# A change to a kernel

A Trainium2 kernel in Tile. Each change is traced through the code before it is run; then its result is given, and at the end why.

## The inputs

From the reference program:

~~~python
D_MODEL = 2048
BATCH = 1
SEQ = 256
DEPTH = 1
GRID_W = 64
CTX_LEN = 256
D_CONV = 2048
CONV_WIDTH = 31
D_RNN = 2048
RNN_BLOCKS = 16
RNN_BW = D_RNN // RNN_BLOCKS
SHORT_CONV = 4
LRU_C = 8.0
EPS = 1e-6
SPLITS = [D_CONV, 2 * D_CONV, 3 * D_CONV, 3 * D_CONV + D_RNN, 3 * D_CONV + 2 * D_RNN,
          3 * D_CONV + 2 * D_RNN + D_MODEL]
D_IN = 3 * D_CONV + 2 * D_RNN + 2 * D_MODEL
RX0 = 3 * D_CONV
RX1 = RX0 + D_RNN
kernel_name = "hybrid_conformer_rglru_dit_block"
_drawn_inputs = setup_inputs
def setup_inputs(seed: int = 0) -> dict:
    key = jax.random.key(seed)
    ks = jax.random.split(key, 24)
    f32 = jnp.float32
    nrm = lambda k, shape, s: jax.random.normal(k, shape, f32) * s
    a0 = jax.random.uniform(ks[20], (DEPTH, 2, D_RNN), f32, 0.9, 0.999)
    s0 = a0 ** (1.0 / LRU_C)
    return {
        "x": nrm(ks[0], (BATCH, SEQ, D_MODEL), 1.0),
        "c": nrm(ks[1], (BATCH, D_MODEL), 1.0),
        "ctx": nrm(ks[2], (BATCH, CTX_LEN, D_MODEL), 1.0),
        "c_ctx": nrm(ks[3], (D_MODEL,), 1.0),
        "w_ada": nrm(ks[4], (DEPTH, D_MODEL, 3 * D_MODEL), 0.5 * D_MODEL ** -0.5),
        "b_ada": nrm(ks[5], (DEPTH, 3 * D_MODEL), 0.01),
        "norm_g": 1.0 + nrm(ks[6], (DEPTH, D_MODEL), 0.05),
        "w_in": nrm(ks[7], (DEPTH, D_MODEL, D_IN), D_MODEL ** -0.5),
        "b_in": nrm(ks[8], (DEPTH, D_IN), 0.01),
        "conv_dw": nrm(ks[9], (DEPTH, CONV_WIDTH, D_CONV), CONV_WIDTH ** -0.5),
        "conv_dw_b": nrm(ks[10], (DEPTH, D_CONV), 0.01),
        "conv_ln_g": 1.0 + nrm(ks[11], (DEPTH, D_CONV), 0.05),
        "conv_ln_b": nrm(ks[12], (DEPTH, D_CONV), 0.01),
        "w_conv_out": nrm(ks[13], (DEPTH, D_CONV, D_MODEL), D_CONV ** -0.5),
        "rnn_conv": nrm(ks[14], (DEPTH, 2, SHORT_CONV, D_RNN), SHORT_CONV ** -0.5),
        "rnn_conv_b": nrm(ks[15], (DEPTH, 2, D_RNN), 0.01),
        "rnn_w_r": nrm(ks[16], (DEPTH, 2, RNN_BLOCKS, RNN_BW, RNN_BW), RNN_BW ** -0.5),
        "rnn_b_r": nrm(ks[17], (DEPTH, 2, D_RNN), 0.01),
        "rnn_w_i": nrm(ks[18], (DEPTH, 2, RNN_BLOCKS, RNN_BW, RNN_BW), RNN_BW ** -0.5),
        "rnn_b_i": nrm(ks[19], (DEPTH, 2, D_RNN), 0.01),
        "rnn_lam": jnp.log(s0) - jnp.log1p(-s0),
        "w_rnn_out": nrm(ks[21], (DEPTH, D_RNN, D_MODEL), D_RNN ** -0.5),
        "w_o": nrm(ks[22], (DEPTH, D_MODEL, D_MODEL), D_MODEL ** -0.5),
        "final_g": 1.0 + nrm(ks[23], (D_MODEL,), 0.05),
    }
def setup_inputs(seed=0):
    import zlib
    import numpy as np
    out = dict(_drawn_inputs(seed))
    spreads = {}
    factors = {'b_ada': 4.516,
     'norm_g': 3.827,
     'b_in': 6.527,
     'conv_dw_b': 8.0,
     'conv_ln_g': 8.0,
     'conv_ln_b': 61.501,
     'rnn_conv_b': 7.09,
     'rnn_b_r': 64.0,
     'rnn_b_i': 51.813}
    for name, (base, spread) in spreads.items():
        noise = np.random.default_rng([zlib.crc32(name.encode()), seed]).standard_normal(out[name].shape)
        drawn = base * np.exp(spread * noise) if base else spread * noise
        out[name] = __import__('jax').numpy.asarray(drawn.astype(out[name].dtype))
    for name, factor in factors.items():
        out[name] = (out[name] * factor).astype(out[name].dtype)
    return out
~~~

## The kernel

This version passes the check below.

~~~python
from collections import deque
from contextlib import ExitStack
import concourse.bass as bass
import concourse.tile as tile
from concourse import mybir
from concourse._compat import with_exitstack
F32 = mybir.dt.float32
F32R = mybir.dt.float32r
AF = mybir.ActivationFunctionType
ALU = mybir.AluOpType
PSUM = bass.MemoryType.PSUM
ADD, MUL, SUB = ALU.add, ALU.mult, ALU.subtract
P = 128
KT = 16
T = 256
GW = 64
CW = 31
NEARLY = 7
XRB = 4
EPS = 1e-6
BUD_XR, BUD_ZR, BUD_R, BUD, BUD_LN = 8.5, 2.8, 3.0, 3.0, 2.6
HSB = 2
SG = 4
BA, BG, BZC, BXR, BZR, BGC, BGR = 0, 16, 32, 48, 64, 80, 96
_PCOLS = {}
_n = 0
for _name, _w in (("b_in", 112), ("b_ada", 96), ("norm_g", 32), ("dw", KT * CW), ("dwb", KT), ("lng", KT),
                  ("lnb", KT), ("rconv", 2 * 4 * KT), ("rcb", 2 * KT), ("br", 2 * KT), ("bi", 2 * KT),
                  ("lam", 2 * KT), ("ident", P), ("sel", 2), ("cc", 2 * KT)):
    _PCOLS[_name] = (_n, _w)
    _n += _w
NPAR = _n
OUT = (2, P, 2048)
XZ = []
for _m in range(KT):
    if NEARLY + _m < KT:
        XZ.append(BXR + NEARLY + _m)
    XZ.append(BZR + _m)
def block_order():
    seq = [("in", b) for b in XZ]
    for m in range(KT):
        seq += [("in", BA + m), ("in", BG + m)]
    seq += [("in", BZC + m) for m in range(KT)]
    seq += [("in", BGR + m) for m in range(KT)]
    seq += [("rnn", m) for m in range(KT)]
    seq += [("in", BGC + m) for m in range(KT)]
    seq += [("conv", m) for m in range(KT)]
    seq += [("o", m) for m in range(KT)]
    return seq
@with_exitstack
def block_kernel(ctx, tc, xcat, xtok, fgrow, par, wada, wearly, wall, wgate, out):
    nc = tc.nc
    V, A, PE, SP = nc.vector, nc.scalar, nc.tensor, nc.sync
    const = ctx.enter_context(tc.tile_pool(name="const", bufs=1))
    wraw_p = ctx.enter_context(tc.tile_pool(name="wraw", bufs=4))
    whl_p = ctx.enter_context(tc.tile_pool(name="whl", bufs=4))
    ps = ctx.enter_context(tc.tile_pool(name="ps", bufs=NEARLY, space=PSUM))
    def psum(name):
        return ps.tile([P, 512], F32, tag="b", name=name)
    pt = const.tile([P, NPAR], F32, name="pt")
    SP.dma_start(out=pt, in_=par)
    def pc(name, i, n=1):
        a, w = _PCOLS[name]
        return pt[:, a + i:a + i + n]
    def pall(name):
        a, w = _PCOLS[name]
        return pt[:, a:a + w]
    ones = const.tile([P, P], F32, name="ones")
    V.memset(ones, 1.0 / 2048.0)
    sel4 = const.tile([P, P], F32, name="sel4")
    V.memset(sel4, 0.0)
    for q in range(4):
        V.memset(sel4[32 * q:32 * q + 1, :], 1.0)
    epst = const.tile([P, 1], F32, name="epst")
    V.memset(epst, EPS)
    csil = const.tile([P, KT, 32], F32, name="csil")
    V.memset(csil, 0.0)
    A.activation(out=csil[:, :, 0:2], in_=pall("cc").rearrange("p (k v) -> p k v", v=2), func=AF.Silu)
    sh2 = const.tile([P, KT, 2], F32, name="sh2")
    sc2 = const.tile([P, KT, 2], F32, name="sc2")
    gth = const.tile([P, KT], F32, name="gth")
    hbin = const.tile([P, 112], F32, name="hbin")
    V.tensor_scalar(out=hbin, in0=pall("b_in"), scalar1=0.5, scalar2=None, op0=MUL)
    hdw = pall("dw")
    V.tensor_scalar(out=hdw, in0=hdw, scalar1=0.5, scalar2=None, op0=MUL)
    hbr = const.tile([P, 2 * KT], F32, name="hbr")
    V.tensor_scalar(out=hbr, in0=pall("br"), scalar1=0.5, scalar2=None, op0=MUL)
    hbi = const.tile([P, 2 * KT], F32, name="hbi")
    V.tensor_scalar(out=hbi, in0=pall("bi"), scalar1=0.5, scalar2=None, op0=MUL)
    m4sp = const.tile([P, 2 * KT], F32, name="m4sp")
    p2sp = const.tile([P, 2 * KT], F32, name="p2sp")
    sp_a = const.tile([P, 2 * KT], F32, name="sp_a")
    sp_b = const.tile([P, 2 * KT], F32, name="sp_b")
    sp_c = const.tile([P, 2 * KT], F32, name="sp_c")
    def softplus():
        lam = pall("lam")
        A.activation(out=sp_a, in_=lam, func=AF.Abs)
        A.activation(out=sp_a, in_=sp_a, func=AF.Exp, scale=-1.0)
        V.tensor_scalar(out=sp_b, in0=sp_a, scalar1=2.0, scalar2=None, op0=ADD)
        V.reciprocal(out=sp_b, in_=sp_b)
        V.tensor_tensor(out=sp_a, in0=sp_a, in1=sp_b, op=MUL)
        V.tensor_tensor(out=sp_b, in0=sp_a, in1=sp_a, op=MUL)
        V.tensor_scalar(out=sp_c, in0=sp_b, scalar1=1.0 / 17, scalar2=1.0 / 15, op0=MUL, op1=ADD)
        for d in (13, 11, 9, 7, 5, 3, 1):
            V.tensor_tensor(out=sp_c, in0=sp_c, in1=sp_b, op=MUL)
            V.tensor_scalar(out=sp_c, in0=sp_c, scalar1=1.0 / d, scalar2=None, op0=ADD)
        V.tensor_tensor(out=sp_c, in0=sp_c, in1=sp_a, op=MUL)
        V.tensor_scalar(out=sp_a, in0=lam, scalar1=-1.0, scalar2=0.0, op0=MUL, op1=ALU.max)
        V.scalar_tensor_tensor(out=sp_c, in0=sp_c, scalar=2.0, in1=sp_a, op0=MUL, op1=ADD)
        V.tensor_scalar(out=m4sp, in0=sp_c, scalar1=-4.0, scalar2=None, op0=MUL)
        V.tensor_scalar(out=p2sp, in0=sp_c, scalar1=2.0, scalar2=None, op0=MUL)
    xh = const.tile([P, KT, 2, T], F32R, name="xh")
    xl = const.tile([P, KT, 2, T], F32R, name="xl")
    hbuf = const.tile([P, KT, T], F32, name="hbuf")
    def split(hi, lo, src):
        A.activation(out=hi, in_=src, func=AF.Copy)
        V.tensor_tensor(out=lo, in0=src, in1=hi.bitcast(F32), op=SUB)
    def load(src, n=1024):
        raw = wraw_p.tile([P, 1024], F32, tag="raw", name="raw")
        SP.dma_start(out=raw[:, :n], in_=src)
        return raw
    def wsplit_hi(raw):
        hi = whl_p.tile([P, 1024], F32R, tag="whi", name="whi")
        A.activation(out=hi, in_=raw, func=AF.Copy)
        return hi
    def wsplit_lo(raw, hi):
        lo = whl_p.tile([P, 1024], F32R, tag="wlo", name="wlo")
        V.tensor_tensor(out=lo, in0=raw, in1=hi.bitcast(F32), op=SUB)
        return lo
    def wsplit(raw, n=1024):
        hi = whl_p.tile([P, 1024], F32R, tag="whi", name="whi")
        lo = whl_p.tile([P, 1024], F32R, tag="wlo", name="wlo")
        split(hi[:, :n], lo[:, :n], raw[:, :n])
        return hi, lo
    def rsqrt(dst, tmp, src):
        A.activation(out=dst, in_=src, func=AF.Sqrt, bias=epst)
        V.reciprocal(out=dst, in_=dst)
        V.tensor_tensor(out=tmp, in0=dst, in1=dst, op=MUL)
        V.scalar_tensor_tensor(out=tmp, in0=src, scalar=EPS, in1=tmp, op0=ADD, op1=MUL)
        V.tensor_scalar(out=tmp, in0=tmp, scalar1=-0.5, scalar2=1.5, op0=MUL, op1=ADD)
        V.tensor_tensor(out=dst, in0=dst, in1=tmp, op=MUL)
    def ada_mms(acc, raw, rnd):
        for q in range(4):
            PE.matmul(out=acc[32 * q:32 * q + 32, :], lhsT=csil[:, 4 * rnd + q, :], rhs=raw[:, T * q:T * q + T],
                      start=(rnd == 0), stop=(rnd == 3), tile_position=(0, 32 * q))
    def ada_row(acc, row_p):
        row = row_p.tile([P, T], F32, tag="row", name="row", bufs=2)
        A.activation(out=row, in_=acc, func=AF.Copy)
        return row
    def ada_sum(tp, row):
        for i in range(2):
            PE.matmul(out=tp[:, i, :], lhsT=row[:, P * i:P * i + P], rhs=pall("sel"), start=True, stop=True)
    def ada_fin(row, g):
        tp = ps0.tile([P, 2, 2], F32, tag="ada", name="tp")
        ada_sum(tp, row)
        j, grp = g % 8, g // 8
        dst = (sh2, sc2)[grp][:, 2 * j:2 * j + 2, :]
        V.tensor_tensor(out=dst, in0=tp, in1=pc("b_ada", 4 * g, 4).rearrange("p (k v) -> p k v", v=2), op=ADD)
        if grp == 1:
            V.scalar_tensor_tensor(out=dst, in0=dst, scalar=1.0,
                                   in1=pc("norm_g", 4 * j, 4).rearrange("p (k v) -> p k v", v=2),
                                   op0=ADD, op1=MUL)
    def stat_mm(acc, x, i):
        q = i % 4
        PE.matmul(out=acc[32 * q:32 * q + 32, :], lhsT=ones[:, :32], rhs=x, start=(i < 4), stop=(i >= KT - 4),
                  tile_position=(0, 32 * q))
    def stat_sum(dst, tmp, acc):
        V.tensor_copy(tmp, acc)
        tot = psum("tot")[:, :T]
        PE.matmul(out=tot, lhsT=sel4, rhs=tmp, start=True, stop=True)
        V.tensor_copy(dst, tot)
    def mm3(acc, first, last, triples):
        n = len(triples)
        for i, (w, x) in enumerate(triples):
            PE.matmul(out=acc, lhsT=w, rhs=x, start=(first and i == 0), stop=(last and i == n - 1))
    with ExitStack() as st:
        ps0 = st.enter_context(tc.tile_pool(name="ps0", bufs=1, space=PSUM))
        sp = st.enter_context(tc.tile_pool(name="start", bufs=1))
        ada_p = st.enter_context(tc.tile_pool(name="ada", bufs=8))
        row_p = st.enter_context(tc.tile_pool(name="row", bufs=2))
        xlo = hbuf.rearrange("p (k s) t -> p k (s t)", s=2)
        xhi = sp.tile([P, KT // 2, 512], F32, name="xhi")
        for i in range(4):
            SP.dma_start(out=(xlo, xhi)[i // 2][:, 4 * (i % 2):4 * (i % 2) + 4, :], in_=xcat[:, 4 * i:4 * i + 4, :])
        def xin(k):
            return (xlo, xhi)[k // 8][:, k % 8, :]
        sqs = sp.tile([P, 512], F32, name="sqs")
        rinv = sp.tile([P, 512], F32, name="rinv")
        rtmp = sp.tile([P, 512], F32, name="rtmp")
        rms = sp.tile([P, 512], F32, name="rms")
        softplus()
        ms = psum("ms")
        for k in range(KT):
            sq = row_p.tile([P, 512], F32, tag="sq", name="sq", bufs=3)
            A.activation(out=sq, in_=xin(k), func=AF.Square)
            stat_mm(ms, sq, k)
        def rms_scale():
            V.tensor_copy(sqs, ms)
            tot = ps0.tile([P, 512], F32, tag="ada", name="tot")
            PE.matmul(out=tot, lhsT=sel4, rhs=sqs, start=True, stop=True)
            V.tensor_copy(rms, tot)
            rsqrt(rinv, rtmp, rms)
        def scale(k):
            V.tensor_tensor(out=xin(k), in0=xin(k), in1=rinv, op=MUL)
        def early(j, w2):
            ks = (2 * j, 2 * j + 1)
            for s in range(2):
                for k in ks:
                    xk = xin(k)[:, T * s:T * s + T]
                    V.tensor_scalar(out=xk, in0=xk, scalar1=sc2[:, k, 1 - s:2 - s], scalar2=sh2[:, k, 1 - s:2 - s],
                                    op0=MUL, op1=ADD)
            for k in ks:
                split(xh[:, k].rearrange("p s t -> p (s t)"), xl[:, k].rearrange("p s t -> p (s t)"), xin(k))
            def products(m):
                hi, lo = w2[m // 4]
                tr3 = []
                for i, k in enumerate(ks):
                    c = 256 * (m % 4) + 128 * i
                    tr3 += [(hi[:, c:c + 128], xh[:, k]), (hi[:, c:c + 128], xl[:, k]), (lo[:, c:c + 128], xh[:, k])]
                mm3(acc0[m].rearrange("p (s t) -> p s t", s=2), j == 0, j == 7, tr3)
            return [lambda m=m: products(m) for m in range(NEARLY)]
        rms_scale()
        acc0 = [psum(f"xr{m}") for m in range(NEARLY)]
        todo = []
        cuts = ((0, 1024), (1024, 256 * NEARLY))
        for j in range(8):
            for i, g in enumerate((8 + j, j)):
                acc = ps0.tile([P, T], F32, tag="ada", name="ada")
                for rnd in range(4):
                    raw = ada_p.tile([P, 1024], F32, tag="ada", name="adaraw")
                    SP.dma_start(out=raw, in_=wada[g, rnd])
                    ada_mms(acc, raw, rnd)
                row = ada_row(acc, row_p)
                if i == 0:
                    wt = [load(wearly[j, :, a:b], b - a) for a, b in cuts]
                    w2 = [wsplit(w, b - a) for w, (a, b) in zip(wt, cuts)]
                for f in todo[:2]:
                    f()
                ada_fin(row, g)
                if i == 0:
                    for f in todo[2:3]:
                        f()
                    scale(2 * j)
                    scale(2 * j + 1)
                todo = todo[3 - i:]
            for f in todo:
                f()
            todo = early(j, w2)
    seq = block_order()
    NS = len(seq)
    raws, parts = {}, {}
    def stage_load(s):
        if s < NS:
            raws[s] = [load(wall[s, h]) for h in range(2)]
    late = []
    def stage_split(s, h):
        for k, raw, hi in late:
            parts[k] = (hi, wsplit_lo(raw, hi))
        late.clear()
        if s < NS:
            raw = raws[s][h]
            late.append(((s, h), raw, wsplit_hi(raw)))
    def block_mms(s, acc, movh, movl, half):
        hi, lo = parts.pop((s, half))
        tr3 = []
        for kk in range(8):
            k = 8 * half + kk
            w = hi[:, 128 * kk:128 * kk + 128]
            tr3 += [(w, movh(k)), (w, movl(k))]
        for kk in range(8):
            tr3 += [(lo[:, 128 * kk:128 * kk + 128], movh(8 * half + kk))]
        mm3(acc, half == 0, half == 1, tr3)
    both = (lambda k: xh[:, k], lambda k: xl[:, k])
    lat = (lambda k: xh[:, k, 1, :], lambda k: xl[:, k, 1, :])
    ctxp = (lambda k: xh[:, k, 0, :], lambda k: xl[:, k, 0, :])
    side = deque()
    carry = [0.0]
    queue = deque([[] for _ in range(8)])
    def defer(n, f):
        queue[n].append(f)
    def run_deferred():
        for f in queue.popleft():
            f()
        queue.append([])
    def run_side(budget):
        carry[0] += budget
        while side and carry[0] > 0:
            cost, f = side.popleft()
            f()
            carry[0] -= cost
        if not side:
            carry[0] = min(carry[0], 0.0)
    ph1 = ExitStack()
    rp = ph1.enter_context(tc.tile_pool(name="rnn", bufs=2))
    XR, HU = {}, {}
    emitted = [-1]
    have_h, have_z, done, held, xr_done = set(), set(), set(), [], []
    def seg(t, d):
        v = t.rearrange("p (s t) -> p s t", s=2)
        return v if d == 0 else v[:, ::-1, :]
    def tap(d, j, m):
        return pc("rconv", (d * 4 + j) * KT + m)
    def r_evac(m, acc):
        xr = XR[m] = rp.tile([P, 2, T], F32, tag="xr", name="xr", bufs=XRB)
        A.activation(out=xr, in_=acc.rearrange("p (s t) -> p s t", s=2), func=AF.Identity,
                     bias=pc("b_in", BXR + m))
        for h in (2 * m, 2 * m + 1):
            r_tick(h)
        if m == KT - 1:
            for h in range(2 * KT, 2 * KT + 3 + SG):
                r_tick(h)
    def r_first(h):
        m, d = h // 2, h % 2
        xc = rp.tile([P, 512], F32, tag="xc", name="xc", bufs=5)
        HU[h] = {"xc": xc}
        A.activation(out=seg(xc, d), in_=XR[m], func=AF.Identity, scale=tap(d, 0 if d else 3, m),
                     bias=pc("rcb", d * KT + m))
        gw = HU[h]["gw"] = rp.tile([P, 256], F32, tag="gw", name="gw", bufs=2)
        SP.dma_start(out=gw, in_=wgate[m, :, 256 * d:256 * d + 256])
    def r_tap(h, j):
        m, d = h // 2, h % 2
        xr, xc = XR[m], seg(HU[h]["xc"], d)
        if d == 0:
            o, i, w = xc[:, :, j:], xr[:, :, :T - j], tap(0, 3 - j, m)
        else:
            o, i, w = xc[:, :, :T - j], xr[:, :, j:], tap(1, j, m)
        V.scalar_tensor_tensor(out=o, in0=i, scalar=w, in1=o, op0=MUL, op1=ADD)
    def r_split_hi(h):
        u = HU[h]
        u["gh"] = rp.tile([P, 256], F32R, tag="gh", name="gh", bufs=2)
        A.activation(out=u["gh"], in_=u["gw"], func=AF.Copy)
        u["ch"] = rp.tile([P, 512], F32R, tag="ch", name="ch", bufs=2)
        A.activation(out=u["ch"], in_=u["xc"], func=AF.Copy)
    def r_split_lo(h, i):
        u = HU[h]
        if i == 0:
            u["gl"] = rp.tile([P, 256], F32R, tag="gl", name="gl", bufs=2)
            V.tensor_tensor(out=u["gl"], in0=u["gw"], in1=u["gh"].bitcast(F32), op=SUB)
        else:
            u["cl"] = rp.tile([P, 512], F32R, tag="cl", name="cl", bufs=2)
            V.tensor_tensor(out=u["cl"], in0=u["xc"], in1=u["ch"].bitcast(F32), op=SUB)
    def r_gates(h):
        m, d = h // 2, h % 2
        u = HU[h]
        gh, gl, ch, cl = u["gh"], u["gl"], u["ch"], u["cl"]
        u["tr"] = rp.tile([P, 512], F32, tag="tr", name="tr", bufs=SG + 2)
        u["ti"] = rp.tile([P, 512], F32, tag="ti", name="ti", bufs=SG + 1)
        u["a"] = rp.tile([P, 512], F32, tag="a", name="a", bufs=SG + 1)
        i = h % 2 * KT + m
        for q, dst, hb in ((0, u["tr"], hbr), (1, u["ti"], hbi)):
            acc = psum("gate")
            c = 128 * q
            mm3(acc, True, True, [(gh[:, c:c + 128], ch), (gh[:, c:c + 128], cl), (gl[:, c:c + 128], ch)])
            A.activation(out=dst, in_=acc, func=AF.Tanh, scale=0.5, bias=hb[:, i:i + 1])
        A.activation(out=u["a"], in_=u["tr"], func=AF.Exp, scale=m4sp[:, i:i + 1], bias=m4sp[:, i:i + 1])
        A.activation(out=u["tr"], in_=u["tr"], func=AF.Tanh, scale=p2sp[:, i:i + 1], bias=p2sp[:, i:i + 1])
        if h % SG == SG - 1:
            for g in range(h - SG + 1, h + 1):
                A.activation(out=HU[g]["tr"], in_=HU[g]["tr"], func=AF.Sqrt)
    def r_mul(h, i):
        u = HU[h]
        if i == 0:
            V.scalar_tensor_tensor(out=u["tr"], in0=u["a"], scalar=1.0, in1=u["tr"], op0=ADD, op1=MUL)
        elif i == 1:
            V.scalar_tensor_tensor(out=u["ti"], in0=u["ti"], scalar=1.0, in1=u["xc"], op0=ADD, op1=MUL)
        else:
            V.tensor_tensor(out=u["ti"], in0=u["ti"], in1=u["tr"], op=MUL)
    def r_scan(h):
        u = HU[h]
        r = (lambda t: t) if h % 2 == 0 else (lambda t: t[:, ::-1])
        V.tensor_tensor_scan(out=r(u["tr"]), data0=r(u["a"]), data1=r(u["ti"]), initial=0.0, op0=MUL, op1=ADD)
    def r_sum(h):
        m = h // 2
        f, b = HU.pop(h - 1)["tr"], HU.pop(h)["tr"]
        del XR[m]
        have_h.add(m)
        if m not in have_z:
            V.tensor_tensor(out=hbuf[:, m], in0=f[:, T:], in1=b[:, :T], op=ADD)
        else:
            hs = rp.tile([P, T], F32, tag="hs", name="hs", bufs=HSB)
            V.tensor_tensor(out=hs, in0=f[:, T:], in1=b[:, :T], op=ADD)
            hz_product(m, hs)
    def hz_product(m, other):
        hb = hbuf[:, m]
        V.scalar_tensor_tensor(out=hb, in0=other, scalar=0.25, in1=hb, op0=MUL, op1=MUL)
        if xr_done:
            hz_split(m)
        else:
            held.append(m)
    def hz_split(m):
        done.add(m)
        defer_split(xh[:, m, 0, :], xl[:, m, 0, :], hbuf[:, m])
    def defer_split(hi, lo, src):
        defer(0, lambda: A.activation(out=hi, in_=src, func=AF.Copy))
        defer(1, lambda: V.tensor_tensor(out=lo, in0=src, in1=hi.bitcast(F32), op=SUB))
    def r_tick(t):
        s1, s2, s3, s4, s5 = (x if 0 <= x < 2 * KT else None for x in (t - 1, t - 2, t - 3, t - 4, t - 3 - SG))
        def add(x, cost, f, *args):
            if x is not None:
                side.append((cost, lambda: f(x, *args)))
        if t < 2 * KT:
            side.append((0.0, lambda: r_first(t)))
        add(s2, 0.0, r_split_hi)
        add(s1, 0.66, r_tap, 1)
        add(s4, 0.6, r_mul, 1)
        add(s1, 0.66, r_tap, 2)
        add(s5, 0.6, r_mul, 0)
        add(s1, 0.66, r_tap, 3)
        add(s2, 0.34, r_split_lo, 0)
        add(s5, 0.6, r_mul, 2)
        add(s2, 0.6, r_split_lo, 1)
        add(s5, 0.6, r_scan)
        if s5 is not None and s5 % 2:
            add(s5, 1.1, r_sum)
        add(s3, 0.0, r_gates)
        side.append((0.0, lambda: emitted.__setitem__(0, t)))
    def evac_zr(m, acc):
        tz = rp.tile([P, T], F32, tag="tz", name="tz", bufs=2)
        direct = m not in have_h
        zz = hbuf[:, m] if direct else rp.tile([P, T], F32, tag="hs", name="zz", bufs=HSB)
        A.activation(out=tz, in_=acc, func=AF.Tanh, scale=0.5, bias=hbin[:, BZR + m:BZR + m + 1])
        A.activation(out=zz, in_=acc, func=AF.Identity, bias=pc("b_in", BZR + m))
        if direct:
            have_z.add(m)
        def product():
            V.scalar_tensor_tensor(out=zz, in0=tz, scalar=1.0, in1=zz, op0=ADD, op1=MUL)
            if not direct:
                have_z.add(m)
                hz_product(m, zz)
        defer(0, product)
    gt = {"n": None, "raw": deque(), "loaded": 0}
    def gt_load():
        n = gt["loaded"]
        if n < 32:
            raw = tp2.tile([P, 1024], F32, tag="gtraw", name="gtraw")
            SP.dma_start(out=raw, in_=wada[16 + n // 4, n % 4])
            gt["raw"].append(raw)
            gt["loaded"] = n + 1
    def gt_step():
        if gt["n"] is None or gt["n"] >= 40:
            return
        j, r = divmod(gt["n"], 5)
        gt["n"] += 1
        if j < 0:
            if r > 2:
                gt_load()
            return
        if r == 0:
            gt["acc"] = psum("ada")[:, :T]
        if r < 4:
            ada_mms(gt["acc"], gt["raw"].popleft(), r)
            gt_load()
            if r == 3:
                gt["row"] = ada_row(gt["acc"], tp2)
        else:
            tp = psum("tp")[:, :4].rearrange("p (a b) -> p a b", b=2)
            ada_sum(tp, gt["row"])
            for i in range(2):
                A.activation(out=gth[:, 2 * j + i:2 * j + i + 1], in_=tp[:, i, 0:1], func=AF.Identity,
                             bias=pc("b_ada", 4 * (16 + j) + 2 * i))
            if j == 7:
                V.tensor_scalar(out=gth, in0=gth, scalar1=0.5, scalar2=None, op0=MUL)
    def slot(s, mov, N, budget):
        acc = psum(f"acc{s}")
        view = acc[:, :N] if N == T else acc.rearrange("p (s t) -> p s t", s=2)
        stage_load(s + 3)
        for h in range(2):
            block_mms(s, view, *mov, h)
            stage_split(s + 2, h)
            run_deferred()
            run_side(budget / 2)
        gt_step()
        return acc if N == 512 else acc[:, :N]
    s = 0
    stage_load(0)
    stage_load(1)
    for h in range(2):
        stage_split(0, h)
    pend = deque()
    def evac_pending(most):
        while pend and (emitted[0] >= 2 * (pend[0][0] - XRB) + 2 or len(pend) > most):
            while emitted[0] < 2 * (pend[0][0] - XRB) + 2:
                run_side(0.5)
            r_evac(*pend.popleft())
    for m in range(NEARLY):
        todo[m]()
        if m == 3:
            stage_split(1, 0)
        pend.append((m, acc0[m]))
        evac_pending(NEARLY)
    stage_split(1, 1)
    stage_load(2)
    for b in XZ:
        if b >= BZR:
            evac_zr(b - BZR, slot(s, lat, T, BUD_ZR))
        else:
            pend.append((b - BXR, slot(s, both, 512, BUD_XR)))
            if b == BXR + KT - 1:
                xr_done.append(True)
        evac_pending(3)
        if xr_done and held:
            hz_split(held.pop(0))
        s += 1
    evac_pending(0)
    while held:
        hz_split(held.pop(0))
    vb = hbuf
    tgc = vb
    av = {}
    ready = []
    ph2 = ExitStack()
    ph2_open = []
    def open_ph2():
        nonlocal cv, zc, tp2, p2
        ph1.close()
        cp = ph2.enter_context(tc.tile_pool(name="conv", bufs=1))
        tp2 = ph2.enter_context(tc.tile_pool(name="ctmp", bufs=2))
        cv = cp.tile([P, KT, T], F32, name="cv")
        zc = cp.tile([P, KT, T], F32, name="zc")
        p2 = cp.tile([P, KT, T], F32, name="p2")
        gt["n"] = -2
    cv = zc = tp2 = p2 = mps = None
    def conv_ops(ms):
        ops = []
        def first(m):
            A.activation(out=cv[:, m], in_=vb[:, m], func=AF.Identity,
                         scale=hdw[:, m * CW + 15:m * CW + 16], bias=pc("dwb", m))
        def tapop(m, j):
            d = j - 15
            n = GW - abs(d)
            o0, i0 = max(0, -d), max(0, d)
            o = cv[:, m].rearrange("p (r c) -> p r c", c=GW)[:, :, o0:o0 + n]
            i = vb[:, m].rearrange("p (r c) -> p r c", c=GW)[:, :, i0:i0 + n]
            V.scalar_tensor_tensor(out=o, in0=i, scalar=hdw[:, m * CW + j:m * CW + j + 1], in1=o, op0=MUL, op1=ADD)
        def mean(m):
            nonlocal mps
            if m == 0:
                mps = psum("mps")[:, :T]
            stat_mm(mps, cv[:, m], m)
        for m in ms:
            ops.append((0.0, lambda m=m: first(m)))
        for j in range(CW):
            if j != 15:
                for m in ms:
                    ops.append((0.37, lambda m=m, j=j: tapop(m, j)))
            if j == 10 and ms[0]:
                for m in ms:
                    ops.append((0.0, lambda m=m: mean(m - 2)))
        if ms[-1] == KT - 1:
            for m in ms:
                ops.append((0.0, lambda m=m: mean(m)))
        return ops
    def vtmp(name):
        if tp2 is None:
            return rp.tile([P, T], F32, tag="tz", name=name, bufs=2)
        return tp2.tile([P, T], F32, tag="ag", name=name, bufs=3)
    def evac_a(m, acc):
        av[m] = vtmp("av")
        A.activation(out=av[m], in_=acc, func=AF.Identity, bias=pc("b_in", BA + m))
    def evac_g(m, acc):
        assert m in done
        tg = vtmp("tg")
        A.activation(out=tg, in_=acc, func=AF.Tanh, scale=0.5, bias=hbin[:, BG + m:BG + m + 1])
        V.scalar_tensor_tensor(out=vb[:, m], in0=tg, scalar=1.0, in1=av.pop(m), op0=ADD, op1=MUL)
        ready.append(m)
    def feed():
        if tp2 is None and not side and not av and not any(queue):
            open_ph2()
        while tp2 is not None and len(ready) > 1:
            side.extend(conv_ops((ready.pop(0), ready.pop(0))))
    feed()
    for m in range(KT):
        evac_a(m, slot(s, lat, T, BUD if tp2 else BUD_R))
        s += 1
        evac_g(m, slot(s, lat, T, BUD if tp2 else BUD_R))
        feed()
        s += 1
    if tp2 is None:
        run_side(1e9)
        while any(queue):
            run_deferred()
        feed()
    for m in range(KT):
        acc = slot(s, lat, T, BUD)
        A.activation(out=zc[:, m], in_=acc, func=AF.Silu, bias=pc("b_in", BZC + m))
        s += 1
    rstd = tp2.tile([P, T], F32, tag="rstd", name="rstd", bufs=1)
    mean = tp2.tile([P, T], F32, tag="mean", name="mean", bufs=1)
    var = tp2.tile([P, T], F32, tag="var", name="var", bufs=1)
    vps = None
    lsq = {}
    def ln_center(m):
        V.tensor_tensor(out=cv[:, m], in0=cv[:, m], in1=mean, op=SUB)
        sq = tp2.tile([P, T], F32, tag="sq", name="sq", bufs=4)
        A.activation(out=sq, in_=cv[:, m], func=AF.Square)
        lsq[m] = sq
        ln_var(m - 3)
    def ln_var(m):
        if m >= 0:
            nonlocal vps
            if m == 0:
                vps = psum("vps")[:, :T]
            stat_mm(vps, lsq.pop(m), m)
    def ln_rstd():
        ln_var(KT - 3)
        ln_var(KT - 2)
        ln_var(KT - 1)
        stat_sum(var, rstd, vps)
        rsqrt(rstd, mean, var)
    def ln_a(m):
        V.tensor_tensor(out=cv[:, m], in0=cv[:, m], in1=rstd, op=MUL)
        A.activation(out=cv[:, m], in_=cv[:, m], func=AF.Silu, scale=pc("lng", m), bias=pc("lnb", m))
    def ln_b(m):
        V.tensor_tensor(out=cv[:, m], in0=cv[:, m], in1=zc[:, m], op=MUL)
        split(xh[:, m, 0, :], xl[:, m, 0, :], cv[:, m])
    side.append((1.0, lambda: stat_sum(mean, rstd, mps)))
    for m in range(KT):
        side.append((0.4, lambda m=m: ln_center(m)))
    side.append((5.0, ln_rstd))
    for m in range(KT + 1):
        if m < KT:
            side.append((0.4, lambda m=m: ln_a(m)))
        if m:
            side.append((0.8, lambda m=m: ln_b(m - 1)))
    for m in range(KT):
        acc = slot(s, lat, T, BUD)
        A.activation(out=p2[:, m], in_=acc, func=AF.Tanh, scale=0.5, bias=hbin[:, BGR + m:BGR + m + 1])
        s += 1
    for m in range(KT):
        acc = slot(s, ctxp, T, BUD)
        V.scalar_tensor_tensor(out=p2[:, m], in0=p2[:, m], scalar=1.0, in1=acc, op0=ADD, op1=MUL)
        s += 1
    for m in range(KT):
        acc = slot(s, lat, T, BUD_LN)
        A.activation(out=tgc[:, m], in_=acc, func=AF.Tanh, scale=0.5, bias=hbin[:, BGC + m:BGC + m + 1])
        s += 1
    run_side(1e9)
    xo = cv.rearrange("p k t -> p (k t)")
    gtb = zc[:, :8].rearrange("p k t -> p (k t)")
    fgb = zc[:, 8:].rearrange("p k t -> p (k t)")
    SP.dma_start(out=fgb, in_=bass.AP(fgrow.tensor, 0, [[0, P], [1, 2048]]))
    for i in range(2):
        SP.dma_start(out=xo[:, 2048 * i:2048 * i + 2048], in_=xtok[i])
    for m in range(KT):
        dg = tp2.tile([P, P], F32, tag="dg", name="dg")
        V.tensor_scalar(out=dg, in0=pall("ident"), scalar1=gth[:, m:m + 1], scalar2=2048.0, op0=MUL, op1=MUL)
        acc = slot(s, ctxp, T, 0.0)
        gps = psum("gps")[:, :P]
        PE.matmul(out=gps, lhsT=ones, rhs=dg, start=True, stop=True)
        A.activation(out=gtb[:, P * m:P * m + P], in_=gps, func=AF.Copy)
        V.scalar_tensor_tensor(out=tgc[:, m], in0=tgc[:, m], scalar=1.0, in1=acc, op0=ADD, op1=MUL)
        V.tensor_tensor(out=p2[:, m], in0=p2[:, m], in1=tgc[:, m], op=ADD)
        split(xh[:, m, 1, :], xl[:, m, 1, :], p2[:, m])
        s += 1
    ssq = tp2.tile([P, 2, 4], F32, tag="ssq", name="ssq", bufs=1)
    rt = tp2.tile([P, 2], F32, tag="rt", name="rt", bufs=1)
    rn = tp2.tile([P, 2], F32, tag="rn", name="rn", bufs=1)
    ms2 = tp2.tile([P, 2, 2], F32, tag="ms2", name="ms2", bufs=1)
    A.activation(out=rn[:, 0:1], in_=epst, func=AF.Sqrt)
    def ochunk(c, i):
        return xo[:, 2048 * i + 512 * c:2048 * i + 512 * c + 512]
    def evac_o(c, i, acc):
        o = ochunk(c, i)
        j = 2 * (2 * c + i)
        t = vb[:, j:j + 2].rearrange("p a t -> p (a t)")
        V.tensor_tensor(out=t, in0=acc, in1=gtb[:, 512 * c:512 * c + 512], op=MUL)
        V.tensor_tensor(out=o, in0=o, in1=t, op=ADD)
        A.activation(out=t, in_=o, func=AF.Square, accum_out=ssq[:, i, c:c + 1])
        if c < 3:
            V.tensor_tensor(out=o, in0=o, in1=fgb[:, 512 * c:512 * c + 512], op=MUL)
    def o_mms(acc, s, kq, h, i):
        hi, lo = parts[s, h]
        for w, y in ((hi, xh), (hi, xl), (lo, xh)):
            for kk in range(2):
                k = 4 * kq + 2 * h + kk
                PE.matmul(out=acc, lhsT=y[:, k, 1, P * i:P * i + P], rhs=w[:, 512 * kk:512 * kk + 512],
                          start=(k == 0 and w is hi and y is xh), stop=(k == KT - 1 and w is lo))
    def finish(i):
        r, v = rn[:, i:i + 1], ms2[:, i, 0:1]
        V.tensor_tensor(out=ms2[:, i], in0=ssq[:, i, 0:2], in1=ssq[:, i, 2:4], op=ADD)
        V.tensor_tensor(out=v, in0=v, in1=ms2[:, i, 1:2], op=ADD)
        V.tensor_scalar(out=v, in0=v, scalar1=1.0 / 2048.0, scalar2=None, op0=MUL)
        rsqrt(r, rt[:, i:i + 1], v)
        o = ochunk(3, i)
        V.scalar_tensor_tensor(out=o, in0=o, scalar=r, in1=fgb[:, 1536:2048], op0=MUL, op1=MUL)
        SP.dma_start(out=out[i, :, 1536:2048], in_=o)
        for c in range(3):
            o = ochunk(c, i)
            if c == 1:
                V.tensor_scalar(out=o, in0=o, scalar1=r, scalar2=None, op0=MUL)
            else:
                A.activation(out=o, in_=o, func=AF.Copy, scale=r)
            SP.dma_start(out=out[i, :, 512 * c:512 * c + 512], in_=o)
    for c in range(4):
        accs = [psum(f"o{c}{i}") for i in range(2)]
        for kq in range(2 if c == 3 else 4):
            stage_load(s + 3)
            for h in range(2):
                for i in range(2):
                    o_mms(accs[i], s, kq, h, i)
                del parts[s, h]
                stage_split(s + 2, h)
            s += 1
        if c < 3:
            for i in range(2):
                evac_o(c, i, accs[i])
    stage_split(NS, 0)
    for i in range(2):
        for q in range(2):
            for h in range(2):
                o_mms(accs[i], s + q, 2 + q, h, i)
        evac_o(3, i, accs[i])
        finish(i)
    ph2.close()
def _pack(i):
    import numpy as np
    def cols(a):
        a = np.asarray(a)
        return np.moveaxis(a.reshape(a.shape[:-1] + (-1, P)), -1, 0)
    sel = np.zeros((P, 2), np.float32)
    for q in range(4):
        for v in range(2):
            sel[32 * q + v, v] = 1.0
    two = lambda a: np.repeat(cols(a)[:, :, None], 2, axis=2)
    cc = np.stack([cols(i["c"][0]), cols(i["c_ctx"])], axis=2)
    parts = {
        "b_in": cols(i["b_in"][0]), "b_ada": two(i["b_ada"][0]), "norm_g": two(i["norm_g"][0]),
        "dw": np.moveaxis(cols(i["conv_dw"][0]), 1, 2), "dwb": cols(i["conv_dw_b"][0]),
        "lng": cols(i["conv_ln_g"][0]), "lnb": cols(i["conv_ln_b"][0]),
        "rconv": cols(i["rnn_conv"][0]), "rcb": cols(i["rnn_conv_b"][0]), "br": cols(i["rnn_b_r"][0]),
        "bi": cols(i["rnn_b_i"][0]), "lam": cols(i["rnn_lam"][0]), "ident": np.eye(P, dtype=np.float32),
        "sel": sel, "cc": cc,
    }
    par = np.concatenate([parts[n].reshape(P, -1) for n in _PCOLS], axis=1)
    xcat = np.concatenate([cols(i["ctx"][0]).transpose(0, 2, 1), cols(i["x"][0]).transpose(0, 2, 1)], axis=2)
    wada = i["w_ada"][0].reshape(4, 4, P, 24, 256).transpose(3, 0, 2, 1, 4).reshape(24, 4, P, 1024)
    def tiles(w):
        return w.reshape(KT, P, -1, P).transpose(2, 1, 0, 3)
    mats = {"in": tiles(i["w_in"][0]), "conv": tiles(i["w_conv_out"][0]), "rnn": tiles(i["w_rnn_out"][0])}
    wo = i["w_o"][0].reshape(4, 2, 2, P, 4, 512).transpose(4, 0, 1, 3, 2, 5).reshape(KT, 2, P, 1024)
    wall = np.stack([wo[m] if a == "o" else mats[a][m].reshape(P, 2, 1024).transpose(1, 0, 2)
                     for a, m in block_order()])
    e = mats["in"][BXR:BXR + NEARLY].reshape(NEARLY, P, 8, 2 * P)
    wearly = e.transpose(2, 1, 0, 3).reshape(8, P, NEARLY * 256)
    g = np.stack([i["rnn_w_r"][0], i["rnn_w_i"][0]], axis=1)
    wgate = g.transpose(2, 3, 0, 1, 4).reshape(KT, P, 512)
    return {"xcat": xcat, "xtok": i["x"][0].reshape(OUT), "fgrow": i["final_g"].reshape(1, -1), "par": par, "wada": wada, "wearly": wearly, "wall": wall, "wgate": wgate}
def unpack(o):
    return o.reshape(1, T, KT * P)
def kernel(**inputs):
    import numpy as _np
    import concourse.bacc as _bacc
    import concourse.tile as _tile
    from concourse import mybir as _mybir
    from concourse.bass_utils import run_bass_kernel_spmd as _run
    nc = _bacc.Bacc("TRN2", target_bir_lowering=False, num_devices=1)
    arrays, args = {}, []
    for name, a in _pack({k: _np.asarray(v) for k, v in inputs.items()}).items():
        a = _np.ascontiguousarray(a)
        arrays[f"in_{name}_dram"] = a
        args.append(nc.dram_tensor(f"in_{name}_dram", a.shape, _mybir.dt.from_np(a.dtype), kind="ExternalInput").ap())
    args.append(nc.dram_tensor("out_0_dram", OUT, _mybir.dt.float32, kind="ExternalOutput").ap())
    with _tile.TileContext(nc) as tc:
        with tc.manual_schedule():
            block_kernel(tc, *args)
    r = _run(nc, [arrays], core_ids=[0])
    return unpack(r.results[0]["out_0_dram"])
~~~

## The check

Each version is built for the chip and then run in the instruction-level simulator with its race detector on. The run must end, and the outputs must be finite and agree with the reference within bounds. A version can fail by a data race, a semaphore race, a deadlock, NaN or inf, wrong values, a read of memory that it has not written, or a refusal by the build. The simulator fills memory that was never written with NaN and refuses most reads of bytes that still belong to an earlier tile. Tile gives a tile its slot at its first write; tiles of one tag take their slots in the order in which the code first writes them, while other ready work may be reordered; a deadlock over slots is found when the kernel is built.

## Change 1, to the kernel above

~~~diff
--- before.py
+++ after.py
@@ -315,7 +315,7 @@
         HU[h] = {"xc": xc}
         A.activation(out=seg(xc, d), in_=XR[m], func=AF.Identity, scale=tap(d, 0 if d else 3, m),
                      bias=pc("rcb", d * KT + m))
-        gw = HU[h]["gw"] = rp.tile([P, 256], F32, tag="gw", name="gw", bufs=2)
+        gw = HU[h]["gw"] = rp.tile([P, 256], F32, tag="gw", name="gw", bufs=3)
         SP.dma_start(out=gw, in_=wgate[m, :, 256 * d:256 * d + 256])
     def r_tap(h, j):
         m, d = h // 2, h % 2
@@ -345,15 +345,18 @@
         gh, gl, ch, cl = u["gh"], u["gl"], u["ch"], u["cl"]
         u["tr"] = rp.tile([P, 512], F32, tag="tr", name="tr", bufs=SG + 2)
         u["ti"] = rp.tile([P, 512], F32, tag="ti", name="ti", bufs=SG + 1)
-        u["a"] = rp.tile([P, 512], F32, tag="a", name="a", bufs=SG + 1)
         i = h % 2 * KT + m
         for q, dst, hb in ((0, u["tr"], hbr), (1, u["ti"], hbi)):
             acc = psum("gate")
             c = 128 * q
             mm3(acc, True, True, [(gh[:, c:c + 128], ch), (gh[:, c:c + 128], cl), (gl[:, c:c + 128], ch)])
             A.activation(out=dst, in_=acc, func=AF.Tanh, scale=0.5, bias=hb[:, i:i + 1])
+    def r_exp(h):
+        u, i = HU[h], h % 2 * KT + h // 2
+        u["a"] = rp.tile([P, 512], F32, tag="a", name="a", bufs=SG + 1)
         A.activation(out=u["a"], in_=u["tr"], func=AF.Exp, scale=m4sp[:, i:i + 1], bias=m4sp[:, i:i + 1])
         A.activation(out=u["tr"], in_=u["tr"], func=AF.Tanh, scale=p2sp[:, i:i + 1], bias=p2sp[:, i:i + 1])
+    def r_sqrt(h):
         if h % SG == SG - 1:
             for g in range(h - SG + 1, h + 1):
                 A.activation(out=HU[g]["tr"], in_=HU[g]["tr"], func=AF.Sqrt)
@@ -400,19 +403,21 @@
                 side.append((cost, lambda: f(x, *args)))
         if t < 2 * KT:
             side.append((0.0, lambda: r_first(t)))
-        add(s2, 0.0, r_split_hi)
         add(s1, 0.66, r_tap, 1)
         add(s4, 0.6, r_mul, 1)
+        add(s3, 0.0, r_gates)
         add(s1, 0.66, r_tap, 2)
         add(s5, 0.6, r_mul, 0)
+        add(s3, 0.0, r_exp)
         add(s1, 0.66, r_tap, 3)
+        add(s5, 0.6, r_mul, 2)
+        add(s2, 0.0, r_split_hi)
+        add(s5, 0.6, r_scan)
         add(s2, 0.34, r_split_lo, 0)
-        add(s5, 0.6, r_mul, 2)
         add(s2, 0.6, r_split_lo, 1)
-        add(s5, 0.6, r_scan)
         if s5 is not None and s5 % 2:
             add(s5, 1.1, r_sum)
-        add(s3, 0.0, r_gates)
+        add(s3, 0.0, r_sqrt)
         side.append((0.0, lambda: emitted.__setitem__(0, t)))
     def evac_zr(m, acc):
         tz = rp.tile([P, T], F32, tag="tz", name="tz", bufs=2)
~~~

### Trace

1. Hunks in order.
 - `gw` goes from `bufs=2` to `bufs=3` ([P,256] F32, 1024 B more in pool `rnn`).
 - `r_gates` loses the `a` tile and the Exp/Tanh pair, which become `r_exp`. The group Sqrt becomes `r_sqrt`. Tags `tr`, `ti`, `a` and PSUM tag `b` are involved.
 - `r_tick` is reordered: gates after `r_mul 1`, exp after `r_mul 0`, `r_split_hi` and `r_split_lo` around mul 2 and scan, `r_sqrt` last.

2. Does the extra kilobyte fit? Bytes per partition:
 - `const`: `pt` 1202×4 = 4808; `ones` and `sel4` 1024; `epst` about 32; `csil` 2048; `sh2`, `sc2`, `gth` 320; `hbin` 448; seven 128 B tiles 896; `xh` and `xl` 65536; `hbuf` 16384. Sum 91496.
 - `wraw` 16384 and `whl` 32768 bring it to 140648.
 - `rnn`: xr 8192, xc 10240, gw 3072, gh 2048, ch 4096, gl 2048, cl 4096, tr 12288, ti 10240, a 10240, hs 2048, tz 2048. Sum 70656, total 211304.
 - The Trainium skill's SBUF page leaves about 208 KiB, 212992. The later phase needs 49152 + 8192 + 2048 + 3072 + 3072 + 4096 + 1024 plus about 128 of small tiles = 70784, slightly more than 70656, and is untouched. The pool fits.

3. Names. `r_exp` binds `u, i = HU[h], h % 2 * KT + h // 2`; the tuple parses as intended and equals the old `i`. `u["a"]` is written at tick h+3 and first read by `r_mul(h, 0)` at tick h+7. `r_gates` still defines `i` before `hb[:, i:i + 1]`.

4. Does gates(h) at tick h+3 still find its operands? `r_split_hi(h)` and both `r_split_lo(h)` run at tick h+2, and `side` is a FIFO. For h=0: splits in tick 2, gates in tick 3. For h=31: splits in tick 33, gates in tick 34. Within tick h+2, hi precedes lo. The three taps of h belong to tick h+1, so `ch` copies a finished `xc`.

5. Slot turnover, with each next user's first write against the last access of the old one:
 - gw: last read at tick h+2, gw[h+3] written at h+3.
 - gh, gl, ch, cl (2 slots): last read in gates at tick h+3; tile h+2 is written at tick h+4.
 - xc (5): last read `r_mul(h,1)` at h+4; xc[h+5] at h+5.
 - ti and a (5): last read by the scan at h+7; the successors at h+8.
 - tr (6): for even h the last read is `r_sum(h+1)` at tick h+8; tr[h+6] is written at h+9, now early in that tick but still later. For odd h, the last read is at h+7.
 Every slot wait therefore points at instructions emitted earlier.

6. Could the group Sqrt come too late or twice? For h=3, `r_sqrt` closes tick 6 after `r_exp(3)`, covering g=0..3. The first consumer is `r_mul(0, 0)` in tick 7. At the end, h=31 gives tick 34; `r_mul(28, 0)` is in tick 35. `HU[0]` is popped in tick 8, after tick 6, so the dictionary lookup holds. Exp reads `tr` before the in-place Tanh, as both are in one function.

7. Chain for s5: mul 0, mul 2, scan, sum remains in order, and mul 1 for the same h happened at tick h+4. `r_scan` overwrites `tr` after mul 2 has read it. The last tick is 38, where s5=31, so nothing is dropped.

8. Can the earlier gates exhaust PSUM? After the early loop m=0,1,2 are evacuated, since `-1 >= 2*(2-4)+2`, and 3..6 stay pending. The first `slot` holds 4+1 = 5 tiles, and two gate tiles make 7. During `evac_pending(3)` pending reaches 5, again plus 2. Later there are 3 pending plus one acc plus 2 gates. Each gate tile's Tanh is emitted at once, so the next gates find free slots.

9. Do costs shift `r_sum`, and with it `have_h`, `done` and the `assert m in done`? All costed items still precede `r_sum`: 1.98+0.6×4+0.94 = 5.32 in both orders. Only zero-cost entries move across it or within the tick, so `r_sum` and `emitted` fall in the same `run_side` call as before. Use of `hs` and `zz` is unchanged.

10. Engine legality: all moved ACT operations read SBUF, or PSUM from the gates, in F32 as before.

11. Weighing: no fault was found. The riskiest new access is gates(h+6) writing `tr` early in tick h+9, closed by `HU.pop(h - 1)["tr"]` being read in `r_sum` at tick h+8. The forecast is a pass.

Verdict before the run: it passes the check (chance of passing: 96 in 100).

### Result

The version passed the check.

## Why change 1 passed

A near version deadlocked:

~~~text
DeadlockException: Deadlock detected!
Tile gw_1817 (needed by I-1818, InstDMACopy from kernel.py::319) is waiting for a slot of tag 'gw' (without tag= or offset=, a tile's tag is its name) of pool 'rnn' (bufs=2); all of that tag's slots are held by gw_1616, gw_1752.
If the tiles on a line above must be live at the same time, raise bufs= for their tag or give some of them another tag.
  line 768, in kernel: with _tile.TileContext(nc) as tc:
~~~

From that version to this one:

~~~diff
--- before.py
+++ after.py
@@ -316,5 +316,5 @@
         A.activation(out=seg(xc, d), in_=XR[m], func=AF.Identity, scale=tap(d, 0 if d else 3, m),
                      bias=pc("rcb", d * KT + m))
-        gw = HU[h]["gw"] = rp.tile([P, 256], F32, tag="gw", name="gw", bufs=2)
+        gw = HU[h]["gw"] = rp.tile([P, 256], F32, tag="gw", name="gw", bufs=3)
         SP.dma_start(out=gw, in_=wgate[m, :, 256 * d:256 * d + 256])
     def r_tap(h, j):
~~~

The weak place is the SP queue. `r_first(t)` issues the `gw` load at the head of tick t, while `gw` of t-2 is still read in that same tick by `r_split_hi` and `r_split_lo`. With `bufs=2` the load must wait for those later readers, and every `stage_load` behind it waits too. The near version's message shows this state: `gw_1817` waits, with `gw_1616` and `gw_1752` holding both slots.

The message does not print the rest of the cycle. Likely it is this: ACT reaches `wsplit_hi` on a weight whose load sits behind the blocked `gw` load, and `r_split_hi` comes after it on ACT. A load first queued in slot s+1 is split at the start of slot s+2. In the earlier kernel `add(s2, 0.0, r_split_hi)` followed `r_first` at no cost. Only the DVE half came later, after 3.18.

With `bufs=3`, `gw` of t reuses the slot of t-3, last read in tick t-1, which is already emitted. The rule comes from the code and the message: a slot wait must not depend on a reader queued behind work that this wait blocks.

The trace in hindsight. Step 5 decided it: "last read at tick h+2, gw[h+3] written at h+3" is exactly what three slots buy. It did not say that two slots would fail or why, and step 11 ranked `tr` as the riskiest access instead of `gw`.

Recounted: `const` about 91500, `rnn` 70656, total about 211300 against about 208 KiB, later phase 70784, tick cost 5.32, last tick 38, seven PSUM tiles. All hold. Step 9 has one false clause, "Only zero-cost entries move across it or within the tick": the diff also moves costed entries within the tick, `r_mul` 2 and `r_scan` ahead of `r_split_lo` 0. Its conclusion stands, because the cost ahead of `r_sum` is still 5.32. 

The pass settles the doubts about space, slot turnover and PSUM tiles in the build and simulator. No step rested on left-out lines. A chip run: not run.

To carry over. When a tile's readers are moved later in a software-pipelined tick, check whether its next load reuses their slot before they are emitted, and what other loads queue behind that blocked load on the same issuing engine.
